# A change to a kernel

A Trainium2 kernel in raw Bass. Each change is traced through the code before it is run; then its result is given, and at the end why.

## The inputs

From the reference program:

~~~python
D_MODEL = 1024
BATCH = 1
SEQ = 512
DEPTH = 2
HEAD_DIM = 64
N_HEADS_A = 8
N_HEADS_B = 8
WIDTH_A = N_HEADS_A * HEAD_DIM
WIDTH_B = N_HEADS_B * HEAD_DIM
DILATED_CONFIGS = ((128, 1), (512, 4), (2048, 16))
SEG = 128
Q_BLOCK = 128
RET_HEADS = 4
RET_QK_DIM = D_MODEL // RET_HEADS
RET_V_DIM = 2 * D_MODEL // RET_HEADS
RET_CHUNK = 128
MLP_HIDDEN = 4 * D_MODEL
RMS_EPS = 1e-6
GN_EPS = 1e-6
EVEN_IN = 3 * WIDTH_A + 3 * WIDTH_B + N_HEADS_B
ODD_IN = 6 * D_MODEL
N_EVEN = (DEPTH + 1) // 2
N_ODD = DEPTH // 2
kernel_name = "hybrid_dilated_fox_retention_trunk"
_drawn_inputs = setup_inputs
def setup_inputs(seed: int = 0) -> dict:
    key = jax.random.key(seed)
    ks = jax.random.split(key, 12)
    f32 = jnp.float32
    out_scale = (2.0 * DEPTH) ** -0.5
    def dense(k, shape, fan_in, scale=1.0):
        return jax.random.normal(k, shape, f32) * (scale * fan_in ** -0.5)
    return {
        "x": jax.random.normal(ks[0], (BATCH, SEQ, D_MODEL), f32),
        "norm_mix_g": 1.0 + 0.02 * jax.random.normal(ks[1], (DEPTH, D_MODEL), f32),
        "norm_ffn_g": 1.0 + 0.02 * jax.random.normal(ks[2], (DEPTH, D_MODEL), f32),
        "even_w_in": dense(ks[3], (N_EVEN, D_MODEL, EVEN_IN), D_MODEL),
        "even_b_f": 2.0 + 0.5 * jax.random.normal(ks[4], (N_EVEN, N_HEADS_B), f32),
        "even_w_out": dense(ks[5], (N_EVEN, WIDTH_A + WIDTH_B, D_MODEL), WIDTH_A + WIDTH_B, out_scale),
        "odd_w_in": dense(ks[6], (N_ODD, D_MODEL, ODD_IN), D_MODEL),
        "odd_w_out": dense(ks[7], (N_ODD, 2 * D_MODEL, D_MODEL), 2 * D_MODEL, out_scale),
        "ffn_w_in": dense(ks[8], (DEPTH, D_MODEL, MLP_HIDDEN), D_MODEL),
        "ffn_w_out": dense(ks[9], (DEPTH, MLP_HIDDEN, D_MODEL), MLP_HIDDEN, out_scale),
        "final_g": 1.0 + 0.02 * jax.random.normal(ks[10], (D_MODEL,), f32),
    }
def setup_inputs(seed=0):
    import zlib
    import numpy as np
    out = dict(_drawn_inputs(seed))
    spreads = {}
    factors = {'norm_mix_g': 3.677, 'norm_ffn_g': 3.289, 'final_g': 2.927}
    for name, (base, spread) in spreads.items():
        noise = np.random.default_rng([zlib.crc32(name.encode()), seed]).standard_normal(out[name].shape)
        drawn = base * np.exp(spread * noise) if base else spread * noise
        out[name] = jnp.asarray(drawn.astype(out[name].dtype))
    for name, factor in factors.items():
        out[name] = (out[name] * factor).astype(out[name].dtype)
    return out
~~~

## The kernel

This version passes the check below. Parts that the changes do not touch are left out, as marked.

~~~python
from contextlib import ExitStack
import numpy as np
import concourse.bass as bass
from concourse import mybir
F32 = mybir.dt.float32
F32R = mybir.dt.float32r
BF16 = mybir.dt.bfloat16
F16 = mybir.dt.float16
ALU = mybir.AluOpType
ACT = mybir.ActivationFunctionType
P = 128
S = 512
D = 1024
TT = S // P
KT = D // P
HD = 64
# ... lines 17 to 34 left out
PRODUCTS = ((0, True, (-1, 6), (-1, 2), (1, 0), False),
# ... lines 36 to 48 left out
SECTION = {section: n for n, section in enumerate(SECTIONS)}
# ... lines 50 to 59 left out
USE = {key: n for n, key in enumerate(USES)}
PRODUCT_KEYS = [(*section, v) for section in SECTIONS if section != ("qk", 0)
                for v in (QK_VALUES if section[0] == "qk" else values_of(*section))]
PRODUCT_COUNT = {key: n for n, key in enumerate(PRODUCT_KEYS)}
SUM_COUNT = {(section, v): 16 * n + 16 for v in (T1, T2, T3, T4)
             for n, section in enumerate(x for x in SECTIONS if x != ("qk", 0) and (x != ("qk", 2) or v in (T3, T4)))}
TILES = {}
for _n, _section in enumerate(SECTIONS):
# ... lines 68 to 77 left out
def load_tile(key):
    return TILES[key[:2]][loads_of(*key[:2]).index(key[2])]
# ... lines 80 to 84 left out
        _loads[load_tile(_key)] += 2 if _section[0] == "qk" else 1
# ... lines 86 to 114 left out
def split_count(kind, n, part, half):
    if kind == "qk" and n:
        i = QK_VALUES.index(part)
# ... lines 118 to 121 left out
    return TILES["qk", n][tile], slice(256 * cols, 256 * cols + 256)
# ... lines 123 to 130 left out
def out_added(p, i, t=1):
    return 14 * p + OUT_ADDS[p].index((i, t)) + 1
# ... lines 133 to 138 left out
E_PANELS = [("v", 0), ("qk", 0), ("qk", 1), ("qk", 2), ("v", 1), ("qk", 3), ("out", 0), ("out", 1)]
# ... lines 140 to 145 left out
def e_job_of(pair, which):
    panel = {0: 1, 1: 2, 2: 3, 3: 5}[pair // 2]
    return e_first_job(panel) + 2 * (pair % 2) + which
def e_lev(job):
    return e_aev(job) - (4 if job < e_first_job(4) else 8)
def e_aev(job):
    return job + 1 if job < GATE_JOB else job
STEPS = {7: [(0, None, None, None)],
         8: [(1, 0, None, None)],
         9: [(2, 1, 0, None)],
         10: [(3, 2, 1, None)],
         11: [(4, 3, 2, 0)],
         12: [(5, 4, 3, None)],
         13: [(6, 5, 4, 1)],
         14: [(7, 6, 5, None)],
         15: [(8, 7, 6, 2)],
         16: [(9, 8, 7, None)],
         17: [(10, 9, None, 3)],
         18: [(11, 10, None, None)],
         21: [(None, None, 8, None)],
         22: [(12, 11, 9, None)],
         23: [(13, 12, 10, 4)],
         24: [(14, 13, 11, None), (15, 14, 12, 5)]}
# ... lines 169 to 175 stand in the diff
UNITS = ((3,), (2,), (1, 0))
ORDER = (3, 2, 1, 0)
# ... lines 178 to 184 stand in the diff
    return h - 1 if h < 8 else h - 2
def early_split(j):
    return j - 1 in STEPS and STEPS[j - 1][0][0] is not None and j < LAST_KEY
def landed_count(h):
    return OWN.index(h) + 1 if h in OWN else h + 1 - sum(own < h for own in OWN)
def value_count(j):
    return j if j < 4 else j - 13
def out_bank(j):
    return {27: 2, 28: 3}.get(j, j % 2)
def value_order(h):
    return (3, 2, 1, 0) if h % 2 else (0, 1, 2, 3)
def trunk(nc, x_in, norm_mix_g, norm_ffn_g, even_w_in, even_b_f, even_w_out, odd_w_in, odd_w_out,
          ffn_w_in, ffn_w_out, final_g, c_ident, c_causal, c_delta, c_lncount, c_decay, out, negc_dram):
    gains = [norm_mix_g[0:1, :], norm_ffn_g[0:1, :], norm_mix_g[1:2, :], norm_ffn_g[1:2, :],
             final_g.rearrange("(a d) -> a d", a=1)]
    x_tiles = x_in.rearrange("b (t p) d -> (b t) p d", p=P)
    out_tiles = out.rearrange("b (t p) d -> (b t) p d", p=P)
    w_even = even_w_in[0]
    w_eout = even_w_out[0]
    w_odd = odd_w_in[0]
    w_oout = odd_w_out[0]
    with ExitStack() as ctx:
        def sb(name, shape, dt=F32):
            return ctx.enter_context(nc.sbuf_tensor(name, shape, dt))
        def sem(name):
            return ctx.enter_context(nc.semaphore(name))
# ... lines 211 to 258 left out
        k_stack = arena_q[:, 2048:4096].rearrange("p (s h n) -> p s h n", s=2, h=2)
        k_lo = [part.rearrange("p (h n) -> p h n", h=2) for part in (x_q[:, 3 * D:4 * D], gain_q[:, :])]
        ROWS = (slice(0, HD), slice(HD, P))
# ... lines 262 to 308 left out
        def residual_part(i, t):
            rows, cols = PRODUCTS[i][4]
            return x[:, 2 * rows + t, 512 * cols:512 * cols + 512]
        def out_part_of(i, t):
            rows, cols = PRODUCTS[i][4]
            return x[:, 2 * (1 - rows) + t, 512 * cols:512 * cols + 512]
# ... lines 315 to 334 left out
        decay = (arena[:, 2048:2560], gain[:, 0:512])
        y_even = arena[:, 2048:4096].rearrange("p (k n) -> p k n", k=4)
        y_odd = arena[:, 8192:10240].rearrange("p (k n) -> p k n", k=4)
        third_tmp = arena[:, 0:1024].rearrange("p (k n) -> p k n", k=4)
        out_ring = [[arena_q[:, o:o + 1024].rearrange("p (k n) -> p k n", k=4) for o in parts]
                    for parts in ((5120, 7168), (4096, 6144), (0, 1024))]
        rv_parts = [arena_q[:, o:o + 2048].rearrange("p (t n) -> p t n", t=TT) for o in (4096, 6144)]
        rv_f = arena[:, 6144:8192].rearrange("p (t n) -> p t n", t=TT)
        ATT_OFF = (0, 512, 896, 1152)
        QK_BANK = (2, 3, 0, 1)
        oT = [arena_r[:, 0:8, :], arena_r[:, 8:16, :]]
        bank = [ctx.enter_context(nc.psum_tensor(f"bank{i}", [P, 512], F32)) for i in range(5)]
        pv = ctx.enter_context(nc.psum_tensor("pv", [P, 1024], F32))
        bank += [pv[:, 0:512], pv[:, 512:1024], ctx.enter_context(nc.psum_tensor("bank7", [P, 512], F32))]
        def parts_of(h):
            if h in OWN:
                return parts_own[OWN.index(h)]
            return parts_f if h >= 8 and h % 2 == 0 else parts_r
# ... lines 353 to 359 stand in the diff
            o = UNIT_AT[u] + P * UNIT_BLOCKS[u]
            return parts_of(h)[:, o:o + P * UNIT_BLOCKS[u]]
        raw_landed = [sem(f"raw_landed{c}") for c in range(4)]
        hi_split = sem("hi_split")
        lo_split = sem("lo_split")
        job_done = sem("job_done")
        aev = sem("aev")
        lev = sem("lev")
        last_key = sem("last_key")
        dev = sem("dev")
        x_landed = [sem(f"x_landed{t}") for t in range(TT)]
        ident_landed = sem("ident_landed")
        const_landed = sem("const_landed")
        wf_landed = sem("wf_landed")
        gain_landed = sem("gain_landed")
        first_gain = sem("first_gain")
        decay_landed = [sem(f"decay_landed{n}") for n in range(2)]
        mask_made = sem("mask_made")
# ... lines 378 to 396 left out
        var_ready = sem("var_ready")
        rstd_ready = sem("rstd_ready")
        xn_ready = sem("xn_ready")
        xnT_done = sem("xnT_done")
        hT_hi = sem("hT_hi")
        hT_lo = sem("hT_lo")
        gate_low = sem("gate_low")
        gate_abs = sem("gate_abs")
        gate_min = sem("gate_min")
        gate_exp = sem("gate_exp")
        gate_ln = sem("gate_ln")
        negc_ready = sem("negc_ready")
        negc_saved = sem("negc_saved")
        table_tmp = sem("table_tmp")
        table_ready = sem("table_ready")
        bias_landed = [sem(f"bias_landed{i}") for i in range(2)]
        score_done = sem("score_done")
        logit_ready = sem("logit_ready")
# ... lines 415 to 423 stand in the diff
        o_summed = sem("o_summed")
        pv_done = sem("pv_done")
        rden_ready = sem("rden_ready")
        o_norm = sem("o_norm")
        oT_done = sem("oT_done")
        oT_hi = sem("oT_hi")
        oT_lo = sem("oT_lo")
        m_landed = [sem(f"m_landed{i}") for i in range(8)]
        m_hi = sem("m_hi")
        m_lo = sem("m_lo")
        t_made = {v: [sem(f"t_made_{v}_{half}") for half in range(2)] for v in (T1, T2, T3, T4)}
        h_copied = sem("h_copied")
        hs_hi = sem("hs_hi")
        hs_lo = sem("hs_lo")
        h_summed = sem("h_summed")
        part_copied = [sem(f"part_copied{n}") for n in range(3)]
        m_relu = sem("m_relu")
        last_relu = sem("last_relu")
# ... lines 442 to 482 left out
        def _(sp):
            def load_x(t):
                sp.dma_start(x[:, t, :], x_tiles[t]).then_inc(x_landed[t], 16)
            def quarter(n, c, srcs):
                if n == 0:
                    pass
                else:
                    sp.wait_ge(lo_split, 4 * n + c - 3)
                for e, src in enumerate(srcs):
                    dst = raw[:, c, e, :]
                    if len(src.shape) == 3:
                        dst = dst.rearrange("p (w n) -> p w n", w=2)
                    sp.dma_start(dst, src).then_inc(raw_landed[c], 16)
# ... lines 496 to 500 left out
            def panel(n, srcs):
                for c in range(4):
                    quarter(n, c, srcs[2 * c:2 * c + 2])
            def e_panel(n):
                kind, i = E_PANELS[n]
                if kind == "v":
                    return plain(w_even, 0, 3 * WA * i + 2 * WA)
                if kind == "qk":
                    return query_key(w_even, 3 * WA * (i // 2) + 256 * (i % 2), WA)
                return plain(w_eout, 0, 512 * i)
            load_x(0)
            first = e_panel(0)
            quarter(0, 0, first[0:2])
            quarter(0, 1, first[2:4])
            load_x(1)
            for c in range(2, 4):
                quarter(0, c, first[2 * c:2 * c + 2])
            load_x(2)
            load_x(3)
            with nc.allow_non_contiguous_dma(reason="eight biases, one a partition"):
                for dst, src in ((causal[:, :], c_causal), (delta, c_delta), (lncount, c_lncount),
                                 (bias_f[:, :], even_b_f.rearrange("a f -> f a"))):
                    sp.dma_start(dst, src).then_inc(const_landed, 16)
# ... lines 524 to 541 stand in the diff
                        turn_parts(0)
                    if v is not None and v + 1 < NHEAD:
                        turn_parts(v + 1)
            panel(1, e_panel(1))
            panel(2, e_panel(2))
            for n in range(1, 6):
# ... lines 548 to 555 stand in the diff
            for t in range(TT):
                load_x(t)
            def split_done(key, half):
                sp.wait_ge(m_lo, split_count(*key, half))
            def added_by(section, values, half):
                for value in values:
                    sp.wait_ge(t_made[value][half], SUM_COUNT[section, value])
            def tile_free(key, half):
                kind, n, part = key
                if (kind, n) == ("mlp", 0):
                    tile = load_tile(key)
                    if tile < 2:
                        sp.wait_ge(lo_split, 4 * (PAN_O - 1) + 2 * tile + half + 1)
                    else:
                        sp.wait_ge(job_done, JOB_O - 4)
                    return
                before = SECTIONS[SECTION[kind, n] - 1]
                if before[0] == "qk" and before[1] and part in ("B12", B22):
                    added_by(before, (T4,), half)
                    split_done((*before, T3 if part == "B12" else T4), half)
                elif before[0] == "qk":
# ... lines 577 to 586 left out
            def block_in(key):
# ... lines 588 to 590 left out
                for half in range(2):
                    tile_free(key, half)
                    dst = raws[tile][:, 1024 * half:1024 * half + 1024].rearrange("p (k n) -> p k n", k=2)
                    if kind == "qk":
                        r0 = 512 * k + 256 * half
                        for kk in range(2):
                            src = w_odd[r0 + P * kk:r0 + P * kk + P, 0:2 * D].rearrange("p (w n) -> p w n", w=2)
                            sp.dma_start(dst[:, kk].rearrange("p (w n) -> p w n", w=2),
# ... lines 599 to 609 left out
                    sp.dma_start(dst, src).then_inc(m_landed[2 * tile + half], 16)
# ... lines 611 to 613 left out
            for t in range(2):
                sp.wait_ge(xn_ready, 16 + 2 * t + 1)
                sp.dma_start(out_tiles[token_tile(4, t)], xn_end[:, t, :]).then_inc(out_saved[t], 16)
            sp.wait_ge(tile_scaled, 1)
            sp.dma_start(out_tiles[token_tile(4, 2)][:, 512:D], xn_last[:, 0, 512:D]).then_inc(out_saved[0], 16)
            sp.wait_ge(first_done, 1)
            sp.dma_start(out_tiles[token_tile(4, 2)][:, 0:512], xn_last[:, 0, 0:512]).then_inc(out_saved[0], 16)
            sp.wait_ge(first_done, 2)
            sp.dma_start(out_tiles[token_tile(4, TT - 1)][:, 0:512], xn_last[:, 1, 0:512]).then_inc(out_saved[1], 16)
            sp.wait_ge(out_saved[0], 16 * 3)
            sp.wait_ge(out_saved[1], 16 * 3)
        @block.tensor
        def _(pe):
# ... lines 627 to 642 left out
            def first_stage(g, i):
# ... lines 644 to 647 left out
                if g % CHUNKS == 0:
                    if op in (S1, S4, S2, S3):
                        pe.wait_ge(hs_lo, 4 * (norm - 1) + (S1, S4, S2, S3).index(op) + 1)
                    else:
                        pe.wait_ge(hT_lo, ht_count(norm, *{A11: (1, 0), A12: (1, 1), A22: (3, 1)}[op]))
                for b in range(2):
# ... lines 654 to 681 left out
                    for m in range(2):
# ... lines 683 to 686 left out
                        for k in range(4):
# ... lines 688 to 691 left out
                            for n, (p, q) in enumerate(PASSES):
# ... lines 693 to 698 left out
            def second_stage(g, i, t, turned=None):
# ... lines 700 to 711 left out
                for k in range(4):
# ... lines 713 to 721 left out
                    for n, (a, b) in enumerate(PASSES):
# ... lines 723 to 725 left out
                if (g, i, t) == (2 * CHUNKS - 1, 6, 1):
                    pe.wait_ge(last_relu, 2 * g + 2)
                    for f, cols in enumerate((LOW, HIGH)):
                        for k in range(4):
                            for n, (a, b) in enumerate(PASSES):
# ... lines 731 to 746 left out
                for _ in range(count):
                    pe.matmul(bank[1][:, :], zeros[:, 0:P], zeros, start=True, stop=True)
            pe.wait_ge(zeros_made, 1)
            keep_busy(WARM_UP)
            pe.wait_ge(ident_landed, 16)
            pe.wait_ge(first_gain, 16)
            pe.transpose(bank[0][:, 0:KT], gain_rows, ident[0:KT, 0:KT]).then_inc(gain_turned, 1)
            keep_busy(2)
            pe.wait_ge(gain_col, 1)
            for k in range(KT):
                mm = pe.transpose(bank[2 + k // 4][:, P * (k % 4):P * (k % 4) + P],
                                  gain_cols[:, k:k + 1].to_broadcast([P, P]), ident[:, :])
                if k % 4 == 3:
                    mm.then_inc(gain_spread, 1)
            keep_busy(3)
            def scores_unit(h, u):
                q = 3 * h + u
                ready = ((4 * h - 1), 4 * h, 4 * h + 1)[u]
                if ready > 0:
# ... lines 766 to 773 stand in the diff
                if h == 0 and u == 0:
                    pe.wait_ge(k_zeros, 4)
                for tb in UNITS[u]:
                    n = P * (tb + 1)
                    tokens = slice(P * tb, P * tb + P)
                    pe.matmul(dst[:, col:col + n], q_stack[:, st, head, tokens], k_stack[:, st, head, 0:n],
                              start=True, stop=False)
                    mm = pe.matmul(dst[:, col:col + n], q_stack[:, st, head, tokens], k_lo[st][:, head, 0:n],
                                   start=False, stop=True)
                    col += n
                mm.then_inc(score_done, 1)
            def gather_values(h):
                if h:
                    pe.wait_ge(o_summed, h)
                pe.wait_ge(value_last, 4 if h < 8 else 8)
                for u in range(3):
                    pe.wait_ge(*landed(h, u))
                    block = UNIT_AT[u]
                    for tb in UNITS[u]:
                        for s in range(tb + 1):
                            hi = turned_of(h)[:, block:block + P]
                            lo = turned_of(h)[:, block + P * UNIT_BLOCKS[u]:block + P * UNIT_BLOCKS[u] + P]
# ... lines 796 to 808 left out
            def out_part(j, ks):
                n = 6 + (j - e_first_job(6)) // 4
                w, t = (n + 1) % 2, (j - e_first_job(6)) % 4
                for k in ks:
# ... lines 813 to 816 left out
                    for i, (a, b) in enumerate(PASSES):
# ... lines 818 to 821 left out
            def e_job_free(j):
# ... lines 823 to 829 left out
                elif p < 25:
                    pe.wait_ge(lev, e_lev(p) + (p == LAST_KEY))
# ... lines 832 to 864 left out
            def project(j, k, stat, mov):
                if k == 0:
                    e_job_free(j)
                for i, (a, b) in enumerate(PASSES):
# ... lines 869 to 881 left out
            mm.then_inc(job_done, 1)
            def k_tile(j, k):
                n = (j - 1) // 4
                q, w = j - e_first_job(n), (n + 1) % 2
                if n >= 6:
                    if k == 0 and j < 27:
                        e_job_free(j)
                    if k == 0 and j >= 27:
                        pe.wait_ge(logit_ready, 4 * NHEAD - (2 if j == 27 else 0))
                    out_part(j, [k])
                    return
                if q == 0 and k % 2 == 0:
                    pe.wait_ge(lo_split, 4 * n + k // 2 + 1)
                if E_PANELS[n][0] == "v":
                    project(j, k, lambda k, a: hT[a][:, k, P * q:P * q + P], lambda k, b: panel_part(w, b, k))
                else:
                    c = 256 * (q % 2) + P * (q // 2)
                    project(j, k, lambda k, a: panel_part(w, a, k)[:, c:c + P], lambda k, b: hT[b][:, k, :])
# ... lines 900 to 907 stand in the diff
                pieces = 10 * len(steps)
                for i, (j, k) in enumerate(jobs_k):
                    k_tile(j, k)
                    for n in range(i * pieces // len(jobs_k), (i + 1) * pieces // len(jobs_k)):
                        attention(*steps[n // 10], n % 10)
            for j in range(GATE_JOB + 1, 25):
                beside(STEPS.get(j - 1, []), [(j, k) for k in range(KT)])
            last = STEPS[24]
            beside(last[0:1], [(25, 0), (25, 1), (25, 2), (25, 3)])
            beside(last[1:2], [(25, 4), (26, 0), (26, 1), (26, 2), (26, 3)])
            beside(TAIL[0:1], [(26, 4), (25, 5), (26, 5), (27, 0), (27, 1), (27, 2)])
            beside(TAIL[1:2], [(27, 3), (27, 4), (27, 5), (28, 0), (28, 1), (28, 2)])
            beside(TAIL[2:3], [(28, 3), (28, 4)])
            beside(TAIL[3:4], [(28, 5)])
            for j in range(25, 29):
                out_part(j, range(EARLY_KT, KT))
            for j in range(29, 33):
                e_job_free(j)
# ... lines 926 to 933 left out
            def qk_part(h, q, part, tokens, waits):
                use = USE["qk", h, part]
                first = QK_BANK[q]
                for k in range(4):
                    if waits:
                        w_ready(use, k)
                    for i, (a, b) in enumerate(PASSES):
                        stat = w_slots[use_slot(use)][:, a, k, P * q:P * q + P]
                        if tokens is None:
# ... lines 943 to 968 left out
            def r_qk(h):
                for i, (op, value, to) in enumerate(QK_ORDER):
                    use = USE["qk", h, i // 2]
                    for m in range(2):
# ... lines 973 to 996 left out
                        for k in range(4):
                            for n, (p, q) in enumerate(PASSES):
# ... lines 999 to 1002 left out
            def r_scores(h):
                for s in range(4):
# ... lines 1005 to 1009 left out
                    for k in range(2):
                        for i, (a, b) in enumerate(PASSES):
# ... lines 1012 to 1015 left out
            def value_gate(h, i, tiles=range(2)):
# ... lines 1017 to 1019 left out
                if h == 0 and op in (S1, S4, S2, S3):
                    pe.wait_ge(hs_lo, 4 + (S1, S4, S2, S3).index(op) + 1)
                for b in tiles:
# ... lines 1023 to 1040 left out
                    for k in range(4):
                        if b == 0:
                            w_ready(use, k)
                        for n, (p, q) in enumerate(PASSES):
# ... lines 1045 to 1049 left out
            def r_values(h, t):
# ... lines 1051 to 1053 left out
                for s in range(t + 1):
                    pe.wait_ge(v_lo, 4 * h + s + 1)
                    o = ATT_OFF[s] + P * (t - s)
                    for i, (a, b) in enumerate(PASSES):
# ... lines 1058 to 1072 left out
            TURNS = {(0, 0, 0): 3, (0, 0, 6): 2, (0, 1, 3): 1, (1, 0, 2): 0}
            def out_product(p, i, t):
# ... lines 1075 to 1087 left out
                for m, (k, n) in enumerate(order):
                    if (i, t, m) in TURNS:
                        turn_tile(h, TURNS[i, t, m])
# ... lines 1091 to 1134 left out
        def _(act):
            def split(n, c, slot, first_job=None):
                if first_job is not None:
                    act.wait_ge(job_done, first_job)
                act.wait_ge(raw_landed[c], 32 * n + 32)
                nc.scalar.activation(panel_quarter(slot, 0, c), raw[:, c], ACT.Copy).then_inc(hi_split, 1)
# ... lines 1141 to 1208 left out
            def h_sum_hi(norm, op):
                act.wait_ge(s_made, sums_of(norm) + (S1, S2, S4, S3).index(op) + 1)
# ... lines 1211 to 1227 left out
            def qk_value_hi(n, value):
                i = QK_VALUES.index(value)
                use, (tile, cols) = USE["qk", n, i // 2], qk_source(n, value)
# ... lines 1231 to 1239 left out
                        act.wait_ge(m_landed[2 * tile + half], LANDED["qk", n, QK_LOAD[value]])
# ... lines 1241 to 1276 left out
            def operand_hi(g, i):
# ... lines 1278 to 1284 left out
                else:
                    act.wait_ge(s_made, sums_of(2 * (g // CHUNKS) + 1) + 4 * (g % CHUNKS + 1) + (S1, S2, S4, S3).index(op) + 1)
# ... lines 1287 to 1394 left out
            split(0, 0, 1)
            split(0, 1, 1)
            hT_parts(0, 0, (0,))
            square_sum(0, 1)
            split(0, 2, 1)
            hT_parts(0, 0, (1,))
            split(0, 3, 1)
# ... lines 1402 to 1410 left out
            def exps(h, tbs):
                for tb in tbs:
                    c = ORDER.index(tb)
# ... lines 1414 to 1422 left out
            def parts_hi(g, u):
                act.wait_ge(prob_ready, 4 * g + (1, 2, 4)[u])
                if same_parts_before(g) is not None:
                    act.wait_ge(*landed(same_parts_before(g), u))
                o, n = OFF[UNITS[u][0]], P * UNIT_BLOCKS[u]
                nc.scalar.activation(hi_of(g, u), prob[:, g % 2, o:o + n], ACT.Copy, scale=P_SCALE).then_inc(p_hi, 1)
            def step(h, g, v, pair, next_split=None):
                for u in range(3):
                    if g is not None:
                        parts_hi(g, u)
                if h is not None:
                    exps(h, UNITS[0])
                if next_split is not None:
                    split_for(next_split)
                if h is not None:
                    exps(h, UNITS[1])
                if pair is not None:
                    output_hi(pair)
                if h is not None:
                    exps(h, UNITS[2])
            def split_for(j):
                n = (j - 1) // 4 if j > GATE_JOB else 0
                q = j - e_first_job(n)
                split(n + 1, q, n % 2, e_first_job(n) if q == 0 else None)
# ... lines 1447 to 1451 left out
            for n, (kind, i) in enumerate(E_PANELS):
                for q in range(4):
                    j = e_first_job(n) + q
                    if j == LAST_KEY or early_split(j):
                        pass
                    elif n < 7:
                        split_for(j)
                    elif q < 2:
                        w_hi(0, 0, q)
                    if kind == "v" and q or n in (1, 5) and q == 0:
                        value_second(3 if n == 1 else j - 1)
                    if kind == "v":
                        act.wait_ge(job_done, j + 1)
                        if i == 0:
                            act.wait_ge(xn_ready, min(q + 1, 3))
                        if i == 1:
                            act.wait_ge(pv_done, 8)
                        nc.scalar.activation(v_parts[:, q, :, HD:2 * HD], bank[e_bank(j)][:, :].rearrange("p (h n) -> p h n", h=NFOX),
                                             ACT.Copy).then_inc(aev, 1)
                    if kind == "qk":
                        pair, which = 2 * i + q // 2, q % 2
                        act.wait_ge(job_done, j + 1)
                        if pair >= 2:
                            act.wait_ge(score_done, 6 * (pair - 1))
                        st, src = pair % 2, bank[j % 2]
                        for head, own in enumerate(ROWS):
                            if which == 0:
# ... lines 1479 to 1493 stand in the diff
                                         ).then_inc(gate_low, 1)
                    act.wait_ge(gate_abs, 1)
                    nc.scalar.activation(gate[:, 2, :], gate[:, 1, :], ACT.Exp, scale=-1.0).then_inc(gate_exp, 1)
                    act.wait_ge(gate_exp, 1)
                    nc.scalar.activation(gate[:, 1, :], gate[:, 2, :], ACT.Ln, bias=1.0).then_inc(gate_ln, 1)
                if n == 5:
                    for st in TAIL:
                        step(*st)
            norm_tiles(1)
            for g in range(CHUNKS):
                mlp(g)
            def qk_copy(h, n):
                sums, value = QK_SUMS[h], (B11, T1, T2)[n]
                if n == 1:
                    act.wait_ge(p_done, product_done(("qk", h, value)))
                    nc.scalar.activation(qf[:, 1, :, HIGH], bank[sums["Y"]][:, :].rearrange("p (k n) -> p k n", k=2),
                                         ACT.Copy).then_inc(qk_copied[1], 1)
                    return
# ... lines 1512 to 1535 left out
            def r_scale(h, t):
                n = value_order(h).index(t)
# ... lines 1538 to 1549 left out
            def out_operand_hi(p, i):
# ... lines 1551 to 1561 left out
                else:
                    act.wait_ge(os_made, 4 * p + (S1, S2, S4, S3).index(op) + 1)
# ... lines 1564 to 1589 left out
            def r_head(h):
                vg = [("vg", h, v) for _, v in FIRST]
                if h == 0:
                    h_sum_hi(2, S1)
                    use_hi_both(vg[0])
                    for q, op in enumerate((S4, S2, S3)):
# ... lines 1596 to 1693 left out
        def _(dve):
            def split(n, c, slot):
                dve.wait_ge(hi_split, 4 * n + c + 1)
                nc.vector.tensor_tensor(panel_quarter(slot, 1, c), raw[:, c], panel_quarter(slot, 0, c).bitcast(F32),
                                        ALU.subtract).then_inc(lo_split, 1)
# ... lines 1699 to 1702 left out
            def normed(norm, t, half=None):
# ... lines 1704 to 1708 left out
                c = slice(0, D) if half is None else slice(512 * half, 512 * half + 512)
# ... lines 1710 to 1745 left out
            def last_variance(part):
# ... lines 1747 to 1756 left out
                own = ssum[:, 1:2] if part == 1 else ssum[:, TT - 1:TT]
                dst, done = (ssum[:, 0:1], sum_joined) if part == 1 else (var[:, TT - 1:TT], var_ready)
                nc.vector.scalar_tensor_tensor(out=dst, in0=own, scalar=1.0 / D, in1=ssum[:, 0:1],
# ... lines 1760 to 1810 left out
            split(0, 0, 1)
# ... lines 1812 to 1814 left out
            split(0, 1, 1)
# ... lines 1816 to 1818 left out
            split(0, 2, 1)
            split(0, 3, 1)
# ... lines 1821 to 1829 left out
            def logits(h, u):
# ... lines 1831 to 1835 left out
                if h >= 2:
                    dve.wait_ge(p_lo, 3 * (h - 2) + u + 1)
                dve.wait_ge(score_done, 3 * h + u + 1)
                col = 0
                for tb in UNITS[u]:
                    n = P * (tb + 1)
                    c = ORDER.index(tb)
# ... lines 1843 to 1852 left out
            def parts_lo(g, u):
                dve.wait_ge(p_hi, 3 * g + u + 1)
                o, n = OFF[UNITS[u][0]], P * UNIT_BLOCKS[u]
                nc.vector.scalar_tensor_tensor(out=lo_of(g, u), in0=prob[:, g % 2, o:o + n], scalar=P_SCALE, in1=hi_of(g, u),
                                               op0=ALU.mult, op1=ALU.subtract).then_inc(p_lo, 1)
# ... lines 1858 to 1871 left out
                    nc.vector.reciprocal(rden[:, pair % 2, :], den[:, pair % 2, :]).then_inc(rden_ready, 1)
                elif h == NHEAD - 1:
                    dve.wait_ge(rden_ready, pair + 1)
                    dve.wait_ge(o_summed, h + 1)
                    heads = o_sb[pair % 2].rearrange("p (k n) -> p k n", k=8)
                    nc.vector.tensor_tensor(heads, heads, rden[:, pair % 2, :].rearrange("p (k o) -> p k o", o=1).to_broadcast([P, 8, HD]),
                                            ALU.mult).then_inc(o_norm, 1)
            def output_lo(pair):
                dve.wait_ge(oT_hi, pair + 1)
                nc.vector.scalar_tensor_tensor(out=oT[1][:, pair, :], in0=bank[7][:, :], scalar=P_SCALE ** -1,
                                               in1=oT[0][:, pair, :].bitcast(F32), op0=ALU.mult,
                                               op1=ALU.subtract).then_inc(oT_lo, 1)
            def key_lo(j, head):
                st, src = (2 * E_PANELS[5][1] + (j - e_first_job(5)) // 2) % 2, bank[j % 2]
                own = ROWS[head]
                done = nc.vector.tensor_tensor(k_lo[st][own, head, :], src[own, :], k_stack[own, st, head, :].bitcast(F32),
                                               ALU.subtract)
                done.then_inc(lev, 1)
# ... lines 1890 to 1895 stand in the diff
                if v is not None:
                    value_sum(v)
                if h is not None:
                    logits(h, 1)
                    logits(h, 2)
                if pair is not None:
                    output_lo(pair)
            def value_rest_of(j):
                c = value_count(j)
                dve.wait_ge(aev, e_aev(j))
                if c == 4:
                    dve.wait_ge(oT_done, 3)
                elif c:
                    dve.wait_ge(value_last, c)
                nc.vector.tensor_tensor(v_rest[c // 4].rearrange("p (h n) -> p h n", h=NFOX),
                                        bank[e_bank(j)][:, :].rearrange("p (h n) -> p h n", h=NFOX),
                                        v_parts[:, c % 4, :, HD:2 * HD], ALU.subtract).then_inc(value_rest, 1)
            for n, (kind, i) in enumerate(E_PANELS):
                for q in range(4):
                    j = e_first_job(n) + q
# ... lines 1916 to 1923 stand in the diff
                    if kind != "out" and n + 1 not in POOL_PANELS:
                        split(n + 1, q, n % 2)
                    if kind == "v":
                        value_rest_of(j)
                    if kind == "qk":
                        pair, which = 2 * i + q // 2, q % 2
                        dve.wait_ge(aev, e_aev(j))
                        st, src = pair % 2, bank[j % 2]
                        for head, own in enumerate(ROWS):
                            if which == 0:
                                last = nc.vector.scalar_tensor_tensor(
                                    out=q_stack[ROWS[1 - head], st, head, :], in0=src[own, :], scalar=HD ** -0.5,
                                    in1=q_stack[own, st, head, :].bitcast(F32), op0=ALU.mult, op1=ALU.subtract)
                            else:
                                last = nc.vector.tensor_tensor(k_lo[st][own, head, :], src[own, :],
                                                               k_stack[own, st, head, :].bitcast(F32), ALU.subtract)
                        last.then_inc(lev, 1)
                    if kind == "out":
# ... lines 1942 to 1944 left out
                        if n < 7:
                            if q == 0:
                                dve.wait_ge(lo_split, 4 * 7)
                            split(n + 1, q, n % 2)
# ... lines 1949 to 1996 left out
            def h_sum_lo(norm, op):
                dve.wait_ge(hs_hi, 4 * (norm - 1) + (S1, S4, S2, S3).index(op) + 1)
# ... lines 1999 to 2167 left out
            def qk_value_lo(n, value):
                i = QK_VALUES.index(value)
                use, (tile, cols) = USE["qk", n, i // 2], qk_source(n, value)
# ... lines 2171 to 2490 left out
        def _(pool):
# ... lines 2492 to 2508 left out
            for n, (st, head) in enumerate(((0, 0), (0, 1), (1, 0), (1, 1))):
                nc.gpsimd.memset(k_lo[st][ROWS[1 - head], head, :].bitcast(F32), 0.0).then_inc(k_zeros, 1)
# ... lines 2511 to 2527 left out
            def split_lo(n, c):
                pool.wait_ge(hi_split, 4 * n + c + 1)
                pool.wait_ge(lo_split, 4 * n + c)
                nc.gpsimd.tensor_tensor(panel_quarter((n + 1) % 2, 1, c), raw[:, c],
                                        panel_quarter((n + 1) % 2, 0, c).bitcast(F32), ALU.subtract).then_inc(lo_split, 1)
            def mask(h, tb, dst=None):
                own = table[:, h % 2, P * tb:P * tb + P]
                nc.gpsimd.tensor_tensor(own if dst is None else dst, own, causal[:, :], ALU.add).then_inc(mask_made, 1)
            def first_masks(h):
                pool.wait_ge(bias_landed[h % 2], 16 * ((h - 8) // 2 + 1))
                mask(h, TT - 1)
                pool.wait_ge(logit_ready, 4 * h)
                mask(h, 0, first_block[:, :])
            def later_masks(h):
                pool.wait_ge(logit_ready, 4 * h + 1)
                mask(h, 2)
                pool.wait_ge(logit_ready, 4 * h + 2)
                mask(h, 1)
            def normalise(pair):
                pool.wait_ge(rden_ready, pair + 1)
                pool.wait_ge(o_summed, 2 * (pair + 1))
                heads = o_sb[pair % 2].rearrange("p (k n) -> p k n", k=8)
                nc.gpsimd.tensor_tensor(heads, heads, rden[:, pair % 2, :].rearrange("p (k o) -> p k o", o=1).to_broadcast([P, 8, HD]),
                                        ALU.mult).then_inc(o_norm, 1)
            for c in range(4):
# ... lines 2553 to 2587 stand in the diff
            split_lo(5, 0)
            normalise(3)
            first_masks(10)
            bias_table(11)
            later_masks(10)
            split_lo(5, 1)
            value_third(4)
            first_masks(11)
            bias_table(12)
            later_masks(11)
            split_lo(5, 2)
            value_third(5)
            bias_table(13)
            first_masks(12)
            split_lo(5, 3)
            value_third(6)
            split_lo(6, 0)
            value_third(7)
            split_lo(6, 1)
            later_masks(12)
            split_lo(6, 2)
            first_masks(13)
            bias_table(14)
            normalise(4)
# ... lines 2612 to 2622 stand in the diff
            def add_tile(value, half, dst, src):
                part = slice(1024 * half, 1024 * half + 1024)
                pool.dma_start(raws[dst][:, part], raws[src][:, part], accum_op=ALU.add).then_inc(t_made[value][half], 16)
            def add_columns(n, value, half, dst, src):
                (to, to_cols), (of, of_cols) = qk_source(n, dst), qk_source(n, src)
                k = slice(2 * half, 2 * half + 2)
                to, of = (raws[tile].rearrange("p (k n) -> p k n", k=4)[:, k, cols] for tile, cols in ((to, to_cols), (of, of_cols)))
                pool.dma_start(to, of, accum_op=ALU.add).then_inc(t_made[value][half], 16)
            def qk_weight_sum(n, value):
                for half in range(2):
                    if value == T1:
                        pool.wait_ge(m_landed[2 * qk_source(n, "B12")[0] + half], LANDED["qk", n, 0])
                        pool.wait_ge(m_lo, split_count("qk", n, B11, half))
                        add_columns(n, T1, half, B11, "B12")
                    elif value == T3:
                        pool.wait_ge(m_landed[2 * qk_source(n, B22)[0] + half], LANDED["qk", n, 1])
                        if n == 2:
                            pool.wait_ge(qk_made, half + 1)
                        else:
# ... lines 2642 to 2692 left out
            def gn_inv_std(h):
                for n, t in enumerate(value_order(h)):
# ... lines 2695 to 2754 left out
~~~

## The check

Each version is built for the chip and then run in the instruction-level simulator with its race detector on. The run must end, and the outputs must be finite and agree with the reference within bounds. A version can fail by a data race, a semaphore race, a deadlock, NaN or inf, wrong values, a read of memory that it has not written, or a refusal by the build. The simulator fills memory that was never written with NaN and refuses most reads of bytes that still belong to an earlier tile.

## Change 1, to the kernel above

~~~diff
--- before.py
+++ after.py
@@ -169,7 +169,6 @@
 LAST_KEY = 24
 TAIL = [(None, 15, 13, None), (None, None, 14, 6), (None, None, 15, None), (None, None, None, 7)]
 OWN = (13, 15)
-COPIED_PAIRS = 6
 EARLY_KT = 6
 WARM_UP = 9
 P_SCALE = 2.0 ** 14
@@ -178,7 +177,9 @@
 OFF = {3: 0, 2: 512, 1: 896, 0: 1152}
 UNIT_BLOCKS = (4, 3, 3)
 UNIT_AT = (0, 8 * P, 14 * P)
-POOL_PANELS = range(2, 7)
+POOL_PANELS = range(5, 7)
+TURNS = ((0,), (1, 2))
+TURN_OF = {u: d for d, units in enumerate(TURNS) for u in units}
 def same_parts_before(h):
     if h == 0 or h == 8 or h in OWN:
         return None
@@ -353,7 +354,7 @@
         def turned_of(h):
             return turned_own[OWN.index(h)] if h in OWN else turned_main
         def landed(h, u):
-            return (p_own if h in OWN else p_landed)[u], 16 * landed_count(h)
+            return (p_own if h in OWN else p_landed)[TURN_OF[u]], 16 * landed_count(h)
         def hi_of(h, u):
             return parts_of(h)[:, UNIT_AT[u]:UNIT_AT[u] + P * UNIT_BLOCKS[u]]
         def lo_of(h, u):
@@ -415,9 +416,8 @@
         prob_ready = sem("prob_ready")
         p_hi = sem("p_hi")
         p_lo = sem("p_lo")
-        p_landed = [sem(f"p_landed{u}") for u in range(3)]
-        p_own = [sem(f"p_own{u}") for u in range(3)]
-        key_copied = sem("key_copied")
+        p_landed = [sem(f"p_landed{d}") for d in range(len(TURNS))]
+        p_own = [sem(f"p_own{d}") for d in range(len(TURNS))]
         value_rest = sem("value_rest")
         value_mid = sem("value_mid")
         value_last = sem("value_last")
@@ -524,18 +524,13 @@
             sp.dma_start(wf[:, :, :], w_even[:, 6 * WA:6 * WA + NFOX].rearrange("(k p) n -> p k n", p=P)
                          ).then_inc(wf_landed, 16)
             def turn_parts(h):
-                for u in range(3):
-                    sp.wait_ge(p_lo, 3 * h + u + 1)
-                    if u == 0 and h:
+                for units in TURNS:
+                    sp.wait_ge(p_lo, 3 * h + units[-1] + 1)
+                    if units[0] == 0 and h:
                         sp.wait_ge(pv_done, {13: 12, 14: 13, 15: 14}.get(h, h))
-                    o, n = UNIT_AT[u], 2 * UNIT_BLOCKS[u]
+                    o, n = UNIT_AT[units[0]], 2 * sum(UNIT_BLOCKS[u] for u in units)
                     sp.dma_start_transpose(turned_of(h)[:, o:o + P * n].rearrange("p (k n) -> p k n", n=P),
-                                           parts_of(h)[:, o:o + P * n]).then_inc(landed(h, u)[0], 16)
-            def copy_keys(pair):
-                sp.wait_ge(aev, e_aev(e_job_of(pair, 1)))
-                for head, own in enumerate(ROWS):
-                    sp.dma_start(k_stack[ROWS[1 - head], pair % 2, head, :].bitcast(F32),
-                                 k_stack[own, pair % 2, head, :].bitcast(F32)).then_inc(key_copied, 16)
+                                           parts_of(h)[:, o:o + P * n]).then_inc(landed(h, units[0])[0], 16)
             def turn_next(steps):
                 for h, g, v, _ in steps:
                     if (h, g) == (1, 0):
@@ -548,8 +543,6 @@
                 for q in range(4):
                     j = e_first_job(n) + q
                     quarter(n + 2, q, e_panel(n + 2)[2 * q:2 * q + 2])
-                    if E_PANELS[n][0] == "qk" and q % 2 and 2 * E_PANELS[n][1] + q // 2 < COPIED_PAIRS:
-                        copy_keys(2 * E_PANELS[n][1] + q // 2)
                     turn_next(STEPS.get(j, []))
             turn_next(TAIL)
             sp.wait_ge(pv_done, NHEAD)
@@ -766,8 +759,6 @@
                     pe.wait_ge(logit_ready, ready)
                 if u == 0:
                     pe.wait_ge(lev, e_lev(e_job_of(h // 2, 1)) + (h == NHEAD - 1))
-                    if h // 2 < COPIED_PAIRS:
-                        pe.wait_ge(key_copied, 32 * (h // 2 + 1))
                 dst = bank[2 + q % 2]
                 col = 0
                 head, st = h % 2, (h // 2) % 2
@@ -900,8 +891,9 @@
             def attention(h, g, v, pair, n):
                 if n == (0 if h == 14 else 1) and v is not None:
                     gather_values(v)
-                if n in (0, 3, 6) and h is not None:
-                    scores_unit(h, n // 3)
+                at = (4, 6, 8) if h == 12 else (0, 3, 6)
+                if n in at and h is not None:
+                    scores_unit(h, at.index(n))
                 if n == 5 and pair is not None:
                     turn_output(pair)
             def beside(steps, jobs_k):
@@ -1479,15 +1471,15 @@
                                 last = nc.scalar.activation(q_stack[own, st, head, :], src[own, :], ACT.Copy,
                                                             scale=HD ** -0.5)
                             else:
-                                for rows in ROWS if pair >= COPIED_PAIRS else (own,):
+                                for rows in ROWS:
                                     last = nc.scalar.activation(k_stack[rows, st, head, :], src[own, :], ACT.Copy)
                                 if j == LAST_KEY and head == 0:
                                     last.then_inc(last_key, 1)
                         last.then_inc(aev, 1)
-                        if j == LAST_KEY:
-                            split(n + 1, q, n % 2)
                     for st in STEPS.get(j, []):
                         step(*st, j + 1 if early_split(j + 1) else None)
+                    if j == LAST_KEY:
+                        split_for(j)
                 if n == 0:
                     act.wait_ge(job_done, GATE_JOB + 1)
                     nc.scalar.activation(gate[:, 2, :], bank[GATE_JOB % 2][32:GATE_COLS, :], ACT.Copy
@@ -1890,6 +1882,9 @@
             def step(h, g, v, pair):
                 if h is not None:
                     logits(h, 0)
+                if h == 14:
+                    dve.wait_ge(aev, e_aev(LAST_KEY))
+                    key_lo(LAST_KEY, 1)
                 if g is not None:
                     for u in range(3):
                         parts_lo(g, u)
@@ -1916,8 +1911,6 @@
                     if j == LAST_KEY:
                         dve.wait_ge(last_key, 1)
                         key_lo(j, 0)
-                        dve.wait_ge(aev, e_aev(j))
-                        key_lo(j, 1)
                         for st in STEPS[j]:
                             step(*st)
                         continue
@@ -2553,35 +2546,23 @@
                 value_third(c)
             pool.wait_ge(const_landed, 16 * 4)
             bias_table(0)
-            split_lo(2, 0)
             bias_table(1)
             pool.wait_ge(negc_ready, 1)
             pool.dma_start(negc_dram, negc).then_inc(negc_saved, 16)
-            split_lo(2, 1)
-            split_lo(2, 2)
-            split_lo(2, 3)
             bias_table(2)
-            split_lo(3, 0)
             bias_table(3)
-            split_lo(3, 1)
             bias_table(4)
-            split_lo(3, 2)
             normalise(0)
             bias_table(5)
-            split_lo(3, 3)
             bias_table(6)
-            split_lo(4, 0)
             normalise(1)
             bias_table(7)
-            split_lo(4, 1)
             pool.wait_ge(negc_saved, 16)
             bias_table(8)
-            split_lo(4, 2)
             normalise(2)
             first_masks(8)
             bias_table(9)
             later_masks(8)
-            split_lo(4, 3)
             first_masks(9)
             bias_table(10)
             later_masks(9)
@@ -2612,11 +2593,11 @@
             later_masks(13)
             first_masks(14)
             bias_table(15)
-            split_lo(6, 3)
             later_masks(14)
             normalise(5)
             first_masks(15)
             later_masks(15)
+            split_lo(6, 3)
             normalise(6)
             pool.wait_ge(score_done, 3 * NHEAD)
             load_gain(1)
~~~

### Trace

1. Hunks in order.
   - `COPIED_PAIRS` goes.
   - `POOL_PANELS` becomes 5..6. `TURNS = ((0,), (1, 2))` and `TURN_OF` are new.
   - `landed` indexes the semaphores by `TURN_OF[u]`. `p_landed` and `p_own` shrink to two each, and `key_copied` goes.
   - `turn_parts` issues two transposes per head instead of three. `copy_keys` and its call go.
   - `scores_unit` loses its `key_copied` wait. Head 12's scores move to pieces 4, 6, 8.
   - ScalarE writes both row halves of `k_stack` for every pair. Its split at `LAST_KEY` moves behind the steps.
   - VectorE's `key_lo(LAST_KEY, 1)` moves into the step with h = 14.
   - GpSimd drops `split_lo` for panels 2, 3, 4, and `split_lo(6, 3)` moves behind `later_masks(15)`.

2. Key copies. Does anything still write the other row half before the scores? `for rows in ROWS: last = nc.scalar.activation(k_stack[rows, st, head, :], src[own, :], ACT.Copy)` writes both halves for both heads, and `last.then_inc(aev, 1)` follows on a strict FIFO engine. VectorE's `k_lo` waits on `aev`, then increments `lev`, and `scores_unit` waits on `lev`. Reuse of stack `st` is held by `act.wait_ge(score_done, 6 * (pair - 1))`. The `key_copied` data is therefore ordered through `aev` and `lev`.

3. Merged transposes. For units (1, 2), o = 8·128 = 1024 and n = 2·(3+3) = 12 blocks, so columns 1024 to 2560 are turned. Unit 2 starts at 14·128 = 1792 = 1024 + 6·128, so the two units are adjacent. The wait is `p_lo, 3h + 3`, which covers both. Each of the two semaphores gets 16 per head, matching `16 * landed_count(h)`. All the transposes are issued from SP, one stream. Head 0, a middle head and head 13 (own semaphores, count 16) agree with the readers.

4. Splits handed to VectorE. With `if kind != "out" and n + 1 not in POOL_PANELS: split(n + 1, q, n % 2)`, n = 0..3 gives panels 1..4 on VectorE, and GpSimd keeps 5 and 6.
   - Count of `lo_split`: VectorE supplies 5 panels · 4 = 20, then GpSimd supplies 21 to 28. `pool.wait_ge(lo_split, 4 * n + c)` orders GpSimd's first split (5, 0) after 20. VectorE's panel 7 waits for 28. No two engines race on the count.
   - Could VectorE wait on a `hi_split` that ScalarE gives only later? In iteration j ScalarE splits either at the start of j or inside the step of j-1, and VectorE asks at the start of j after its own step of j-1. Inside the step of j-1 ScalarE needs only VectorE's logits for that step, which come first. The order holds for the first trip (panel 2) and the last (panel 4).

5. Head 12. The step (12, 11, 9) runs beside job 23, after `STEPS[22]` has been entered. PE does `gather_values(9)` at n = 1, then scores at 4, 6, 8. The gather needs `o_summed` 9, from `value_sum(8)` in `STEPS[21]`, and the turned head 9, which SP issues for v = 8 in `STEPS[21]`. VectorE waits at `logits(12, 0)` until piece 4, and nothing in pieces 0 to 3 needs VectorE work behind that. The later order is satisfiable.

6. `key_lo(LAST_KEY, 1)` now follows `logits(14, 0)`. Its reader is `scores_unit(15, 0)`, whose `lev` wait has `+ (h == NHEAD - 1)`. Heads 14 and 15 share the pair, and head 14 needs only `key_lo(j, 0)`. PE's head-14 scores do not need the second `key_lo`, so VectorE gets past `logits(14, 0)` and then supplies it.

7. `split_lo(6, 3)`: who waits for its count? It is quarter index 4·6 + 3 = 27, so it raises `lo_split` from 27 to 28. SP's `quarter` executes `sp.wait_ge(lo_split, 4 * n + c - 3)`, and for `quarter(7, 3, ...)` the value is 28 + 3 - 3 = 28. That call is in the loop `for n in range(1, 6)` at n = 5, q = 3. The job there is 24: `split_for` and `k_tile` give panel 5 to jobs with (j - 1)//4 = 5, that is 21 to 24, so q = 3 is j = 24 = `LAST_KEY`. The statement after it in the same iteration is `turn_next(STEPS.get(j, []))`. SP therefore issues none of `STEPS[24]`'s transposes until `lo_split` is 28.

8. Which transposes are those? `turn_next` calls `turn_parts(v + 1)`. `STEPS[24] = [(14, 13, 11, None), (15, 14, 12, 5)]` gives heads 12 and 13. Head 12 is not turned earlier: `STEPS[23]` has v = 10 and turns 11.

9. What does PE need from them? In the step (15, 14, 12, 5), `n == (0 if h == 14 else 1)` places `gather_values(12)` at piece 1. It executes `pe.wait_ge(*landed(12, u))`, with value 16·13 = 208 on `p_landed[0]`. Heads 0 to 11 supply 12·16 = 192. Only `turn_parts(12)` makes up the rest, so PE stays at piece 1 until SP is past `quarter(7, 3)`. `scores_unit(15, 1)` is at piece 3 and `scores_unit(15, 2)` at piece 6, both behind it in PE's program order.

10. What does count 28 need now?
    - GpSimd: `split_lo(6, 3)` stands after `later_masks(15)`, which waits for `logit_ready` 4·15 + 2 = 62. Four counts belong to each head (units of 1, 1 and 2 blocks), so 62 needs the second unit of head 15's logits. `logits` waits `score_done, 3 * h + u + 1` = 47, which is `scores_unit(15, 1)`.
    - ScalarE: `split_for(j)` for j = 24 now follows `for st in STEPS.get(j, [])`. The step with h = 15 ends with `exps(15, UNITS[2])`. The wait lines inside `exps` are left out, but the GpSimd arm suffices alone.

11. The cycle:
    - SP holds at `lo_split` 28, before `turn_parts(12)`.
    - PE holds at `landed(12, 0)`, before `scores_unit(15, 1)`.
    - VectorE holds at `score_done` 47.
    - GpSimd holds at `logit_ready` 62, before `split_lo(6, 3)`, the only instruction that can give `lo_split` 28.

    Could another producer supply the 28th count? VectorE's next splits are panel 7's, behind `dve.wait_ge(lo_split, 4 * 7)`. None can.

12. Did the earlier order also hold this cycle? There `split_lo(6, 3)` followed `bias_table(15)` and `first_masks(14)`, whose wait is `logit_ready` 56, all of head 13. ScalarE split before the steps of job 24. Head 13's logits belong to `STEPS[23]`, so 28 was reachable before `turn_parts(12)` was required. Both moves remove that freedom.

13. PE's own use of that quarter, k = 6 and 7 of the output panel, lies in `out_part(j, range(EARLY_KT, KT))` after the tail. A late split would suit PE. The raw-buffer reload on SP is the consumer that cannot wait so long, because SP's queue also carries the transposes.

14. Weighing. Keys, merged turns, split counts and the late `key_lo` are ordered by printed waits. The waits of the four-engine cycle lie in printed lines, and the cycle depends on no timing, so every schedule reaches it during job 24's steps, before any output is written. The forecast is a deadlock.

Verdict before the run: it deadlocks (chance of passing: 3 in 100).

### Result

The version deadlocked.

~~~text
DeadlockException: Deadlock detected!
simulate(): machine quiescent with 45 timeline(s) still parked — deadlock:
  core 0 I-12477: parked on SemWait { wait: SyncWait { sync_type: semaphore, id: 162, ant_name: Some("p_hi"), wait_mode: sem_ge_imm, wait_value: Some(43), wait_reg: None }, receive_overhead_ns: 7 }
  core 0 I-14837: parked on SemWait { wait: SyncWait { sync_type: semaphore, id: 160, ant_name: Some("logit_ready"), wait_mode: sem_ge_imm, wait_value: Some(62), wait_reg: None }, receive_overhead_ns: 35 }
  core 0 I-2147: parked on SemWait { wait: SyncWait { sync_type: semaphore, id: 164, ant_name: Some("p_landed0"), wait_mode: sem_ge_imm, wait_value: Some(208), wait_reg: None }, receive_overhead_ns: 29 }
[cut]
~~~

## Trying a fix

Steps 7 to 11 found this cycle. The `p_landed0` wait for 208 = 16·13 needs `turn_parts(12)`, and `logit_ready` 62 is `later_masks(15)`. `p_hi` 43 = 3·14 + 1 places VectorE at `parts_lo(14, 0)`, earlier than step 11 says. The message is cut. Both late splits must precede SP's need.

~~~diff
--- before.py
+++ after.py
@@ -1477,8 +1477,8 @@
                                     last.then_inc(last_key, 1)
                         last.then_inc(aev, 1)
+                    if j == LAST_KEY:
+                        split_for(j)
                     for st in STEPS.get(j, []):
                         step(*st, j + 1 if early_split(j + 1) else None)
-                    if j == LAST_KEY:
-                        split_for(j)
                 if n == 0:
                     act.wait_ge(job_done, GATE_JOB + 1)
@@ -2595,8 +2595,8 @@
             bias_table(15)
             later_masks(14)
+            split_lo(6, 3)
             normalise(5)
             first_masks(15)
             later_masks(15)
-            split_lo(6, 3)
             normalise(6)
             pool.wait_ge(score_done, 3 * NHEAD)
~~~

ScalarE gives `hi_split` 28 before the steps of job 24. GpSimd then needs only `logit_ready` 58, from head 14's second unit, which uses turned head 11 and not head 12. So `lo_split` reaches 28 and SP can issue `turn_parts(12)`. No count changes, and the split of quarter 27 stays behind `later_masks(14)`. The risk is a fault in the merged transposes, the key writes or a left-out wait that the deadlock hid; the printed orders make a pass likely. Chance of passing: 85 in 100.

The patched version passed the check.

The run confirms that the two moves together end the deadlock and that nothing behind it fails; no run tested either alone, and the patched version was not run on a chip. It is a cure: count 28 no longer depends on head 12's transpose. It gives up ScalarE's split behind the steps and GpSimd's behind head 15's masks. The order of load and transposes on SP is another place to mend.

## Why change 1 failed

The rule comes from the code: each engine runs its queue in program order, and here the waits close a ring.

The ring has a second arm, through ScalarE: `split_for(j)`, moved behind the steps, gives `hi_split` 28 only after `parts_hi(14, 0)`, which waits for head 12's transpose because `same_parts_before(14)` is 14 − 2 = 12.

The passing kernel put ScalarE's split before the steps and `split_lo(6, 3)` before `later_masks(14)`.

A chip would hang as well (not run); the Trainium skill's page on debugging hangs lists unsatisfiable semaphore waits as a cause.

The trace in hindsight. The trace's forecast was right. Steps 7 to 10 decided it: SP's wait for 28 ahead of `turn_parts(12)`, and 62 for GpSimd; 28, 208, 47 and 62 recount correctly.

Step 11 is false in "VectorE holds at `score_done` 47": in the step (15, 14, 12, 5) `parts_lo(14, 0)` precedes `logits(15, 1)`. Its ring also omits ScalarE. PE's arm still blocks `scores_unit(15, 1)`, so the deadlock stands.

Step 4 is too strong in "ScalarE needs only VectorE's logits for that step": `parts_hi`, which comes before the split in a step, also waits for an earlier head's transpose, and SP issues that only after `p_lo`. For the splits of step 4 those waits are met, as the patched run shows; at job 24 the same wait is ScalarE's arm of the ring.

The unseen `exps` lines were set aside, not relied on. The patched version keeps the edits of steps 2 to 6, so the key, merged-transpose and split-count doubts are settled for the simulator.

To carry over. When a split that frees a buffer is moved later, find the load that waits for its count, and check that nothing queued behind that load on the same issuing engine is needed to reach the split.
